# A change to a kernel

A Trainium2 kernel in Tile. Each change is traced through the code before it is run; then its result is given, and at the end why.

## The inputs

From the reference program:

~~~python
D_MODEL = 1024
BATCH = 1
SEQ = 1024
DEPTH = 1
HEAD_DIM = 64
D_A = D_MODEL // 4
D_B = 3 * D_MODEL // 8
D_C = 3 * D_MODEL // 8
D_MIX = D_A + D_B + D_C
N_HEADS_A = D_A // HEAD_DIM
N_BLOCKS_B = D_B // HEAD_DIM
N_HEADS_C = D_C // HEAD_DIM
CHUNK = 128
CONV_B = 4
LRU_C = 8.0
LORA_W = 64
LORA_A = 64
LORA_G = 128
D_FF = 2816
CONV_FF = 3
N_MOD = 6
EPS = 1e-6
LN_EPS = 1e-5
GN_EPS = 64e-5
P_A = 2 * D_A
P_B = 2 * D_B
P_C = 3 * D_C + LORA_W + LORA_A + LORA_G
P_IN = P_A + P_B + P_C
_first_inputs = first_inputs
_narrow_inputs = first_inputs
CHUNK_2 = 64
D_MIX_2 = D_MODEL
S5_WIDTH = D_MIX_2 // 2
S5_GROUP = 16
S5_GROUPS = S5_WIDTH // S5_GROUP
S5_STATE = 64
S5_DT_MIN = 0.001
S5_DT_MAX = 0.1
RET_WIDTH = D_MIX_2 - S5_WIDTH
RET_HEADS = 4
RET_DV = RET_WIDTH // RET_HEADS
RET_DK = RET_DV // 2
D_IN = S5_WIDTH + 2 * RET_HEADS * RET_DK + 2 * RET_WIDTH
CONV_W = 3
ROPE_BASE = 10000.0
DEEPNORM_ALPHA = (2.0 * DEPTH) ** 0.25
DEEPNORM_BETA = (8.0 * DEPTH) ** -0.25
def setup_inputs(seed=0):
    out = dict(first_inputs(seed))
    for name, value in second_inputs(seed + 1).items():
        if name != "x":
            out[name + "_2"] = value
    return out
def setup_inputs(seed=0):
    import zlib
    import numpy as np
    out = dict(_drawn_inputs(seed))
    spreads = {}
    factors = {'rwkv_k_k': 2.694, 's5_lambda_re_2': 3.237, 's5_glu_b_2': 8.0, 's5_out_gain_2': 4.303}
    for name, (base, spread) in spreads.items():
        noise = np.random.default_rng([zlib.crc32(name.encode()), seed]).standard_normal(out[name].shape)
        drawn = base * np.exp(spread * noise) if base else spread * noise
        out[name] = __import__('jax').numpy.asarray(drawn.astype(out[name].dtype))
    for name, factor in factors.items():
        out[name] = (out[name] * factor).astype(out[name].dtype)
    return out
~~~

## The kernel

This version passes the check below. Parts that the changes do not touch are left out, as marked.

~~~python
import math
from contextlib import ExitStack
from itertools import chain
import numpy as np
import concourse.bass as bass
from concourse import mybir
F32 = mybir.dt.float32
F32R = mybir.dt.float32r
AF = mybir.ActivationFunctionType
ALU = mybir.AluOpType
PSUM = bass.MemoryType.PSUM
DRAM = bass.MemoryType.DRAM
P = 128
D = 1024
S = 1024
# ... lines 16 to 22 stand in the diff
DECAY = -math.exp(-0.5)
ALPHA = 2.0 ** 0.25
_PAR = [
    ("c", 8), ("b_mod", 48), ("norm_mix", 8), ("norm_ffn", 8), ("norm_final", 8),
    ("lru_conv_w", 12), ("lru_conv_b", 3), ("lru_b_a", 3), ("lru_b_x", 3), ("lru_lambda", 3),
    ("sgu_ln_g", 2), ("sgu_ln_b", 2), ("rwkv_mu", 11), ("rwkv_w0", 3), ("rwkv_a0", 3),
    ("rwkv_k_k", 3), ("rwkv_k_a", 3), ("rwkv_r_k", 3), ("rwkv_ln_w", 3), ("rwkv_ln_b", 3),
    ("ffn_conv_w", 66), ("ffn_conv_b", 22),
    ("s5_d_2", 4), ("s5_glu_b_2", 4), ("s5_out_gain_2", 4), ("ret_gn_gain_2", 4),
    ("ln1_g_2", 8), ("ln1_b_2", 8), ("ffn_conv_w_2", 66), ("ffn_conv_b_2", 22),
# ... lines 33 to 40 left out
def _constants():
# ... lines 42 to 45 left out
    def put(name, a):
        off[name] = (sum(c.shape[1] for c in cols), a.shape[1])
        cols.append(np.ascontiguousarray(a.astype(f)))
    put("ident", np.eye(P))
    head = (i[:, None] // 64) == (i[None, :] // 64)
    put("ones", np.ones((P, P)))
# ... lines 52 to 59 left out
    blocks = (i[:, None] // 32) == (i[None, :] // 32)
    put("bm", blocks)
# ... lines 62 to 68 left out
    sm = np.ones((P, 64))
    sm[:, 0] = 0.0
    put("scanm", sm)
    put("eps", np.tile(np.array([[EPS, LN_EPS, GN_EPS]]), (P, 1)))
# ... lines 73 to 100 left out
def _down(w):
    out = []
    a = 0
    for gs in GROUPS:
        fw = 1024 // gs
        blk = w[a * P:(a + gs) * P].reshape(gs, P, D // fw, fw).transpose(2, 1, 0, 3)
        out.append(blk.reshape(D // fw, P, 1024))
        a += gs
# ... lines 109 to 112 left out
def layout(inp):
# ... lines 114 to 116 left out
    for n, k in _PAR:
# ... lines 118 to 120 left out
        par.append(a)
# ... lines 122 to 129 left out
    A["w_out"] = _wtiles(np.roll(g["w_out"][0], 384, 0), list(range(8)))
# ... lines 131 to 134 left out
    for n, nm in enumerate(("lru_w_a", "lru_w_x")):
# ... lines 136 to 141 left out
    A["up1"] = _wtiles(g["ffn_w_up"][0], list(range(44)))
    A["down1"] = _down(g["ffn_w_down"][0])
    w = g["w_in_2"][0]
    A["w_in2"] = _wtiles(np.concatenate([w[:, 512:1024], w[:, 1536:], w[:, :512]], 1), list(range(12)))
# ... lines 146 to 149 left out
    st = lambda a, b: np.ascontiguousarray(np.concatenate([a, b], 0))
    lr, li = g["s5_lambda_re_2"][0].T, g["s5_lambda_im_2"][0].T
    dt = np.broadcast_to(g["s5_log_step_2"][0][None, :], (64, 32))
    A["s5lam"] = np.concatenate([st(lr, lr), st(li, li), st(dt, dt)], 1)
    br, bi = (g[n][0].transpose(1, 0, 2).reshape(64, 512) for n in ("s5_b_re_2", "s5_b_im_2"))
    cr, ci = (g[n][0].transpose(2, 0, 1).reshape(64, 512) for n in ("s5_c_re_2", "s5_c_im_2"))
    A["s5b"] = np.concatenate([st(br, bi), st(bi, br)], 1)
    A["s5c"] = np.concatenate([st(cr, ci), st(ci, cr)], 1)
# ... lines 158 to 164 left out
    A["w_out2"] = _wtiles(g["w_out_2"][0], list(range(8)))
    A["up2"] = _wtiles(g["ffn_w_up_2"][0], list(range(44)))
    A["down2"] = _down(g["ffn_w_down_2"][0])
    return A
class K:
    def __init__(self, tc, A, ctx, dbg=None):
        self.tc, self.nc, self.A, self.ctx = tc, tc.nc, A, ctx
        self.dbgs = dbg or {}
        pool = lambda name, bufs=1, **k: ctx.enter_context(tc.tile_pool(name=name, bufs=bufs, **k))
# ... lines 174 to 176 left out
        self.wp = pool("wp", 3)
        self.gp = pool("gp", 5)
# ... lines 179 to 184 left out
        self.con_t = self.cst.tile([P, CONST.shape[1]], F32, name="con")
# ... lines 186 to 191 left out
    def con(self, name):
        o, k = COFF[name]
        return self.con_t[:, o:o + k]
    def small(self, n, name):
        return self.cst.tile([P, n], F32, name=name, tag=name)
    def m2(self, name="m2", w=512, dt=F32):
        return self.mp.tile([P, 528], dt, name=name, tag="m2")[:, 0:w]
# ... lines 199 to 202 left out
    def mt(self, w, name, bufs=2):
        return self.mp.tile([P, w], F32, name=name, tag=name, bufs=bufs)
    def x4(self, n, w=512):
        return self.mp.tile([P, 520], F32, name=f"x4{n}", tag=f"x4{n}", bufs=1)[:, 0:w]
    def ps(self, name="px"):
        return self.px.tile([P, 512], F32, name=name, tag="px")
    def pmm(self, name="pm"):
        return self.pm.tile([P, 512], F32, name=name, tag="pm")
# ... lines 211 to 214 left out
            self.nc.sync.dma_start(self.dbgs[name], ap)
    def load(self, src):
        raw = self.wp.tile([P, 1024], F32, name="wr", tag="wr", bufs=2)
        self.nc.sync.dma_start(raw, src)
        return raw
    def unit(self, src, raw=None):
        nc = self.nc
        raw = self.load(src) if raw is None else raw
        h = self.wp.tile([P, 1024], F32R, name="wh", tag="wh")
        l = self.wp.tile([P, 1024], F32R, name="wl", tag="wl")
        nc.scalar.copy(h, raw)
        nc.vector.tensor_sub(l, raw, h.bitcast(F32))
        return h, l
    def split(self, src):
        nc = self.nc
        h = self.ap.tile([P, T], F32R, name="ah", tag="a")
        l = self.ap.tile([P, T], F32R, name="al", tag="a")
        nc.scalar.copy(h, src)
        nc.vector.tensor_sub(l, src, h.bitcast(F32))
        return h, l
    def mm3(self, ps, w, x, start, stop):
        mm = self.nc.tensor.matmul
        mm(ps, w[1], x[0], start=start, stop=False)
        mm(ps, w[0], x[1], start=False, stop=False)
        mm(ps, w[0], x[0], start=False, stop=stop)
    def gemm(self, u, xs, ps=None):
        ps = self.pmm() if ps is None else ps
        n = len(xs)
        for k, x in enumerate(xs):
            sl = slice(k * P, k * P + P)
            self.mm3(ps, (u[0][:, sl], u[1][:, sl]), x, k == 0, k == n - 1)
        return ps
# ... lines 247 to 267 stand in the diff
        nc = self.nc
        acc = self.gp.tile([P, T], F32, name="sq", tag="sq", bufs=1)
        for k, x in enumerate(tiles):
            if k == 0:
                nc.scalar.square(acc, x)
            else:
                t = self.gp.tile([P, T], F32, name="sqt", tag="cv")
                nc.scalar.square(t, x)
                (eng or nc.vector).tensor_add(acc, acc, t)
        return acc
    def norm_mod(self, tiles, G, SH, rb=None):
        out = []
        rb = self.rstd(self.sumsq(tiles), EPS) if rb is None else rb
        nc = self.nc
        for k, x in enumerate(tiles):
            t = self.gp.tile([P, T], F32, name="nt", tag="cv")
            nc.vector.scalar_tensor_tensor(t, x, G[:, k:k + 1], rb, op0=ALU.mult, op1=ALU.mult)
            h = self.ap.tile([P, T], F32R, name="ah", tag="a")
            l = self.ap.tile([P, T], F32R, name="al", tag="a")
            nc.scalar.activation(h, t, AF.Identity, bias=SH[:, k:k + 1])
            nc.vector.scalar_tensor_tensor(l, t, SH[:, k:k + 1], h.bitcast(F32), op0=ALU.add, op1=ALU.subtract)
            out.append((h, l))
        return out
    def norm_slowly(self, tiles):
        nc = self.nc
        rb = self.rstd(self.sumsq(tiles), EPS)
        yield
        for x in tiles:
            nc.gpsimd.tensor_mul(x, x, rb)
            yield
    def mod_slowly(self, tiles, G, SH, out):
        nc = self.nc
        for k, x in enumerate(tiles):
            nc.gpsimd.tensor_scalar(x, x, G[:, k:k + 1], SH[:, k:k + 1], op0=ALU.mult, op1=ALU.add)
            out.append(self.split(x))
            yield
    def mod_init(self):
# ... lines 305 to 307 left out
        self.mod = self.small(48, "mod")
    def mod_chunk(self, m, new, eng):
        nc = self.nc
        for n in range(2):
            acc = self.gp.tile([P, T], F32, name="macc", tag="cv")
            for k in range(KT):
                r = new("wm")
                (nc.scalar if k % 2 and eng is nc.vector else nc.sync).dma_start(r, self.A["w_mod"][k * P:k * P + P, m * 1024 + n * T:m * 1024 + n * T + T])
                c = self.cact[:, k:k + 1]
                if k == 0:
                    eng.tensor_scalar(acc, r, c, None, op0=ALU.mult)
                elif eng is nc.vector:
                    eng.scalar_tensor_tensor(acc, r, c, acc, op0=ALU.mult, op1=ALU.add)
                else:
                    eng.tensor_scalar(r, r, c, None, op0=ALU.mult)
                    eng.tensor_add(acc, acc, r)
                if k % 2:
                    yield
            ps = self.pmm("mod")
            for f in range(4):
                nc.tensor.matmul(ps[:, f:f + 1], acc[:, f * P:f * P + P], self.con("ones")[:, 0:1], start=True, stop=True)
            o = 8 * m + 4 * n
            nc.vector.tensor_add(self.mod[:, o:o + 4], ps[:, 0:4], self.par("b_mod", o, 4))
            yield
    def gain(self, norm, sc, name):
        g = self.small(8, name)
        self.nc.vector.scalar_tensor_tensor(g, self.mod[:, sc * 8:sc * 8 + 8], 1.0, self.par(norm, 0, 8), op0=ALU.add, op1=ALU.mult)
        return g
    def consts1(self):
# ... lines 337 to 340 left out
        self.state = [self.small(64, f"st{j}") for j in range(3)]
        for j in range(3):
            nc.vector.memset(self.state[j], 0.0)
    def consts0(self):
        nc = self.nc
        self.mu1 = self.small(11, "mu1")
        nc.vector.tensor_scalar(self.mu1, self.par("rwkv_mu", 0, 11), -1.0, 1.0, op0=ALU.mult, op1=ALU.add)
        self.ka1 = self.small(3, "ka1")
        nc.vector.tensor_scalar(self.ka1, self.par("rwkv_k_a", 0, 3), -1.0, 1.0, op0=ALU.mult, op1=ALU.add)
# ... lines 350 to 352 left out
        nc.scalar.activation(a, a, AF.Exp, scale=-1.0)
        nc.scalar.activation(a, a, AF.Ln, bias=1.0)
# ... lines 355 to 364 left out
    def conv(self, ps, taps, bias, tail, half, out):
        nc = self.nc
        n = len(taps)
        nc.scalar.activation(out, ps, AF.Identity, bias=bias, scale=taps[0])
        for d in range(1, n):
            nc.vector.scalar_tensor_tensor(out[:, d:], ps[:, :T - d], taps[d], out[:, d:], op0=ALU.mult, op1=ALU.add)
            if half:
                nc.vector.scalar_tensor_tensor(out[:, 0:d], tail[:, n - 1 - d:n - 1], taps[d], out[:, 0:d], op0=ALU.mult, op1=ALU.add)
        if not half:
            nc.scalar.copy(tail, ps[:, T - n + 1:T])
    def w_in(self, half, hs, pre=()):
# ... lines 376 to 379 left out
        for i, tl in enumerate(WIN_C):
            ps = self.gemm(pre[i] if i < len(pre) else self.unit(A["w_in"][i]), hs)
            o = self.gp.tile([P, T], F32, name="pc", tag="cv")
            j = tl - 10
            nc.scalar.activation(o, ps, AF.Copy, scale=self.mu1[:, j:j + 1])
            mu = self.par("rwkv_mu", j)
            nc.vector.scalar_tensor_tensor(o[:, 1:], ps[:, :T - 1], mu, o[:, 1:], op0=ALU.mult, op1=ALU.add)
            if half:
                nc.vector.scalar_tensor_tensor(o[:, 0:1], self.tail_c[:, j:j + 1], mu, o[:, 0:1], op0=ALU.mult, op1=ALU.add)
            else:
                nc.scalar.copy(self.tail_c[:, j:j + 1], ps[:, T - 1:T])
            nc.sync.dma_start(pd[j], o)
            yield
        uv = [self.unit(A["w_inv"][n]) for n in range(2)]
        for b2 in range(2):
            ps = self.pmm()
            for b in range(2):
                sl = slice((2 * b2 + b) * P, (2 * b2 + b + 1) * P)
# ... lines 398 to 405 left out
            v = self.gp.tile([P, T], F32, name="pv", tag="cv")
# ... lines 407 to 409 left out
        for n in range(2):
            ps = self.gemm(self.unit(A["w_in"][11 + n]), hs)
            u = self.gp.tile([P, T], F32, name="pu", tag="cv")
# ... lines 413 to 415 left out
        for n in range(6):
            ps = self.gemm(self.unit(A["w_in"][13 + n]), hs)
            o = self.gp.tile([P, T], F32, name="pb", tag="cv")
# ... lines 419 to 425 left out
    def take(self, half, j, name, new=None):
        t = (new or self.m2)(name)
        self.nc.sync.dma_start(t, self.pd[half][j])
        return t
    def sgu(self, half, put, new):
# ... lines 431 to 436 left out
        ps = self.ps("rsw")
        for q in range(2):
            for h in range(2):
                nc.tensor.matmul(ps[64 * h:64 * h + 64, q * P:q * P + P], self.con("ones")[:, 0:64], w4[:, 2 * q + h, :], start=True, stop=True)
# ... lines 441 to 444 left out
        for b2 in range(2):
            v = self.take(half, 13 + b2, "sv", new)
            vv = v.rearrange("p (b d) -> p b d", b=2)
            for b in range(2):
                st = self.mt(6, "bst")
# ... lines 450 to 512 left out
    def rwkv(self, half, j, put, new):
# ... lines 514 to 516 left out
        ident = self.con("ident")
# ... lines 518 to 521 left out
        ps = self.ps("lo")
        mm(ps, self.lora[0:64, sl], xwa[0:64], start=True, stop=True)
        nc.scalar.activation(sg, ps, AF.Sigmoid, bias=self.par("rwkv_w0", j))
        a = self.m2("a")
        ps = self.ps("lo")
        mm(ps, self.lora[64:128, sl], xwa[64:128], start=True, stop=True)
        nc.scalar.activation(a, ps, AF.Sigmoid, bias=self.par("rwkv_a0", j))
        rn = self.m2("rn")
        nc.scalar.activation(rn, k, AF.Square, scale=self.par("rwkv_k_k", j))
        ps = self.ps("ss")
# ... lines 532 to 552 left out
        nc.scalar.activation(cm, cm, AF.Exp, scale=DECAY)
# ... lines 554 to 569 left out
        nc.scalar.activation(a, a, AF.Identity, scale=self.par("rwkv_k_a", j), bias=self.ka1[:, j:j + 1])
# ... lines 571 to 628 left out
        ps = self.ps("tv")
# ... lines 630 to 636 left out
        ps = self.ps("ta")
# ... lines 638 to 643 left out
        ps = self.ps("xx")
# ... lines 645 to 653 left out
            ps = self.ps("n1")
# ... lines 655 to 673 left out
        F = [self.m2("F") for _ in range(2)]
# ... lines 675 to 677 left out
        bm = lambda n: self.con(n).rearrange("p (q t) -> p q t", q=4).unsqueeze(1).to_broadcast((P, 4, 4, 32))
        ps = self.ps("n3")
# ... lines 680 to 686 left out
        X = self.mt(256, "X", 4)
        Xv = X.rearrange("p (u t) -> p u t", u=8)
        for s in range(2):
            qs = slice(64 * s + 32, 64 * s + 64)
# ... lines 691 to 693 left out
        for u in range(8):
            for s in range(2):
                a0, a1 = slice(64 * s, 64 * s + 32), slice(64 * s + 32, 64 * s + 64)
                mm(pn[a0, 1, u], Xv[a1, u], TTv[a1, 1, u], start=True, stop=True, tile_position=(64 * s + 32, 64 * s))
        for s in range(2):
            a0 = slice(64 * s, 64 * s + 32)
# ... lines 700 to 702 left out
        W = self.m2("W")
        W3 = W.rearrange("p (u k) -> p u k", u=8)
        for h in range(2):
# ... lines 706 to 709 left out
            nc.scalar.copy(W3[:, 4 * h:4 * h + 4], p4[:, :, 0])
            for s in range(2):
                rs = slice(64 * s, 64 * s + 64)
                for n in range(2):
                    nc.vector.tensor_scalar(UV4[n][rs, :, s, 64 * h:64 * h + 64], p4[rs, h2[n], 1], -1.0, None, op0=ALU.mult)
        yield
        MR, pss = [], [self.ps("mr").rearrange("p (c n k) -> p c n k", c=4, n=2) for _ in range(2)]
        for c in range(4):
            for h in range(2):
                hs_ = slice(64 * h, 64 * h + 64)
                for n in range(2):
                    for s in range(2):
                        rs = slice(64 * s, 64 * s + 64)
                        rhs = M[h][s][rs, c, 64 * s:64 * s + 64] if n else BT4[c // 2][rs, c % 2, s, hs_]
                        mm(pss[s][hs_, c, n], W3[rs, 4 * h + c], rhs, start=True, stop=True)
        for s in range(2):
            m = new("MR").rearrange("p (c n k) -> p c n k", c=4, n=2)
            nc.vector.tensor_sub(m[:, :, 0], self.con("id64").unsqueeze(1).to_broadcast((P, 4, 64)), pss[s][:, :, 0])
            for n in range(2):
                nc.vector.tensor_sub(m[:, h2[n], 1], A4[n][:, :, 3 * s], pss[s][:, h2[n], 1])
            MR.append(m)
# ... lines 731 to 734 left out
        for ch in range(CH):
            c, s = ch // 2, 1 - ch % 2
            ps = self.ps("sc")
            for h in range(2):
                hs_ = slice(64 * h, 64 * h + 64)
# ... lines 740 to 745 left out
        ps = self.ps("oo")
        for ch in range(CH):
            c, s = ch // 2, 1 - ch % 2
            for h in range(2):
                hs_ = slice(64 * h, 64 * h + 64)
# ... lines 751 to 754 left out
        nc.scalar.copy(y, ps)
        t = self.m2("yt")
        nc.scalar.square(t, ps)
        pv = self.ps("gn")
        mm(pv, self.con("hones"), t, start=True, stop=True)
        nc.scalar.activation(t, pv, AF.Sqrt, scale=1.0 / 64, bias=self.eps(GN_EPS))
        nc.vector.reciprocal(t, t)
        nc.vector.tensor_mul(y, y, t)
        nc.scalar.activation(y, y, AF.Identity, scale=self.par("rwkv_ln_w", j), bias=self.par("rwkv_ln_b", j))
# ... lines 764 to 769 left out
    def scan_mask(self):
        if not hasattr(self, "scm"):
            self.scm = self.small(512, "scm")
            self.nc.gpsimd.tensor_copy(self.scm.rearrange("p (c t) -> p c t", c=8),
                                       self.con("scanm").unsqueeze(1).to_broadcast((P, 8, 64)))
        return self.scm
    def mix1(self, half, late=None):
# ... lines 777 to 779 left out
        new = self.m2 if half else self.a2
        rest = chain(self.sgu(half, put, new), self.lru(half, put, new))
        pair = lambda j, new: self.rwkv(half, j, put, new)
        if half:
            yield from chain(pair(0, new), pair(1, new), pair(2, new), rest)
        else:
# ... lines 786 to 788 left out
            while act:
                if n == LATE:
                    act.append(pair(1, self.a2))
                for g in list(act):
                    if next(g, "end") == "end":
                        act.remove(g)
                        if todo:
                            act.append(todo.pop(0))
# ... lines 797 to 809 left out
    def acts(self, name):
        out = []
        for t, here in self.out[name]:
            if not here:
                src = t
                t = self.gp.tile([P, T], F32, name="ya", tag="cv")
                self.nc.sync.dma_start(t, src)
            out.append(self.split(t))
        return out
    def w_out1(self, half, ys, xs):
        nc = self.nc
        for f in range(8):
            ps = self.gemm(self.unit(self.A["w_out"][f]), ys)
            x = self.xp.tile([P, T], F32, name="x", tag="x")
            nc.sync.dma_start(x, self.A["xT"][f, :, half * T:half * T + T])
            nc.vector.scalar_tensor_tensor(x, ps, self.mod[:, 16 + f:17 + f], x, op0=ALU.mult, op1=ALU.add)
            xs.append(x)
            yield
    def ffn(self, blk, half, hs, acc, last=None):
        nc, A = self.nc, self.A
        sfx = "" if blk == 1 else "_2"
        up, down = A[f"up{blk}"], A[f"down{blk}"]
        tails = self.tails.setdefault(blk, self.small(44, f"ft{blk}"))
# ... lines 833 to 858 stand in the diff
                n = first + i
                ps = self.gemm(self.unit(up[n]), hs)
                cv = self.gp.tile([P, T], F32, name="cv", tag="cv")
                taps = [self.par("ffn_conv_w" + sfx, 22 * (2 - d) + n) for d in range(3)]
                self.conv(ps, taps, self.par("ffn_conv_b" + sfx, n), tails[:, 2 * n:2 * n + 2], half, cv)
                nc.scalar.activation(cv, cv, AF.Silu)
                cvs.append(cv)
                yield
            gt = []
            for i in range(gs):
                n = first + i
                ps = self.gemm(self.unit(up[22 + n]), hs)
                nc.vector.tensor_mul(cvs[i], cvs[i], ps)
                gt.append(self.split(cvs[i]))
                yield
            if pend is not None:
                yield from down_group(pend)
            pend = (first, gs, gt)
            first += gs
# ... lines 878 to 897 stand in the diff
        NG = 32
        self.Ed, self.Fd = (self.dram([8, P, 512], n) for n in ("s5E", "s5F"))
        self.Gd = self.dram([P, 4096], "s5G")
        self.tab = self.dram([4, 2, P, 520], "s5t")
        sgn = self.con("sign")
        q = {}
        def sm(name):
            q[name] = self.cst.tile([P, NG], F32, name="s5" + name, tag="s5" + name)
            return q[name]
        lam = self.m2("s5lam", 96)
        nc.sync.dma_start(lam, A["s5lam"])
        lr, li, ls = (lam[:, 32 * n:32 * n + 32] for n in range(3))
        ar, th, mag, kq, sn, sh, cs = (sm(n) for n in ("ar", "th", "mag", "kq", "sn", "sh", "cs"))
        t0, t1 = sm("t0"), sm("t1")
# ... lines 912 to 915 left out
        self.rho = rho = sm("rho")
        nc.scalar.activation(rho, ar, AF.Exp, scale=8.0)
        big = 12582912.0
        nc.vector.tensor_scalar(kq, th, 1.0 / (2 * math.pi), big, op0=ALU.mult, op1=ALU.add)
# ... lines 920 to 923 left out
        for cc in (c1, c2, c3):
            nc.vector.scalar_tensor_tensor(th, kq, -cc, th, op0=ALU.mult, op1=ALU.add)
        nc.scalar.activation(sn, th, AF.Sin)
        nc.scalar.activation(sh, th, AF.Sin, scale=0.5)
        mul(cs, sh, sh)
        nc.vector.tensor_scalar(cs, cs, -2.0, 1.0, op0=ALU.mult, op1=ALU.add)
        br, bi = sm("br"), sm("bi")
        mul(br, mag, cs)
        mul(bi, mag, sn)
        wr, wi, dn = sm("wr"), sm("wi"), sm("dn")
        mul(dn, lr, lr)
        mul(t0, li, li)
        add(dn, dn, t0)
        nc.vector.reciprocal(dn, dn)
# ... lines 938 to 940 left out
        add(wr, wr, t1)
# ... lines 942 to 956 left out
        for k in range(1, 8):
# ... lines 958 to 962 left out
            add(PI[:, :, k], PI[:, :, k], t0)
# ... lines 964 to 981 left out
        for n, t in enumerate((pw, rv, W1, W2, C1, C2)):
# ... lines 983 to 985 left out
    def s5_tables(self):
        nc = self.nc
        t0, t1, cs, sn = self.s5t
        sgn = self.con("sign")
        gmul, gadd, gsub = nc.gpsimd.tensor_mul, nc.gpsimd.tensor_add, nc.gpsimd.tensor_sub
        for _ in range(3):
            gmul(t0, cs, cs)
            gmul(t1, sn, sn)
            gmul(sn, sn, cs)
            gsub(cs, t0, t1)
            nc.gpsimd.tensor_scalar(sn, sn, 2.0, None, op0=ALU.mult)
        for b in range(4):
            gs = slice(8 * b, 8 * b + 8)
            Ct, St = (self.m2("s5tab", 520) for _ in range(2))
            C3, S3 = (t.rearrange("p (g n) -> p g n", g=8) for t in (Ct, St))
            nc.gpsimd.memset(C3[:, :, 0], 1.0)
            nc.gpsimd.memset(S3[:, :, 0], 0.0)
            nc.gpsimd.tensor_copy(C3[:, :, 1], cs[:, gs])
            nc.gpsimd.tensor_copy(S3[:, :, 1], sn[:, gs])
            tq = self.m2("s5tq", 256).rearrange("p (g n) -> p g n", g=8)
            m = 1
            while m < 64:
                cm, sm_ = (t[:, :, m:m + 1].to_broadcast((P, 8, m)) for t in (C3, S3))
                lo, hi = slice(1, m + 1), slice(m + 1, 2 * m + 1)
                gmul(C3[:, :, hi], C3[:, :, lo], cm)
                gmul(tq[:, :, 0:m], S3[:, :, lo], sm_)
                gmul(S3[:, :, hi], S3[:, :, lo], cm)
                gsub(C3[:, :, hi], C3[:, :, hi], tq[:, :, 0:m])
                gmul(tq[:, :, 0:m], C3[:, :, lo], sm_)
                gadd(S3[:, :, hi], S3[:, :, hi], tq[:, :, 0:m])
                m *= 2
            nc.gpsimd.tensor_scalar(St, St, sgn, -1.0, op0=ALU.mult, op1=ALU.mult)
            for n, t in enumerate((Ct, St)):
                nc.gpsimd.dma_start(self.tab[b, n], t)
            yield
    def s5_mats(self):
        nc, A = self.nc, self.A
        gmul, gadd, gsub = nc.gpsimd.tensor_mul, nc.gpsimd.tensor_add, nc.gpsimd.tensor_sub
        mul, add = nc.vector.tensor_mul, nc.vector.tensor_add
# ... lines 1025 to 1027 left out
        ts = []
        for n in range(6):
            t = self.m2("s5m", 528 if n == 2 else 512)
            nc.sync.dma_start(t[:, 0:512], self.s5m[n])
            ts.append(t)
        nc.gpsimd.memset(ts[2][:, 512:528], 0.0)
        (PR, PI), (QR, QI) = p3(ts[0]), p3(ts[1])
        W1p = ts[2]
        W1, W2, C1, C2 = (gc(t) for t in ts[2:])
# ... lines 1037 to 1042 left out
        def make(b):
            gs = slice(4 * b, 4 * b + 4)
            wb = lambda t: t[:, gs].unsqueeze(2).to_broadcast(sh4)
            pb = lambda t: t[:, gs].unsqueeze(3).to_broadcast(sh4)
            E, tmp = self.m2("s5E"), self.m2("s5tmp")
            mul(v4(E), wb(W1), pb(QR))
            mul(v4(tmp), wb(W2), pb(QI))
            add(E, E, tmp)
            F, tmp = self.m2("s5F"), self.m2("s5tmp")
            gmul(v4(F), wb(C1), pb(PR))
            gmul(v4(tmp), wb(C2), pb(PI))
# ... lines 1054 to 1065 left out
                nc.tensor.transpose(ps[:, g * P:g * P + P], E[:, g * P:g * P + P], self.con("ident"))
# ... lines 1067 to 1119 left out
                nc.tensor.transpose(pt[:, i * P:i * P + P], o[:, i * P:i * P + P], self.con("ident"))
# ... lines 1121 to 1149 left out
    def s5(self, half, put):
        nc = self.nc
        mul, add, sub = nc.vector.tensor_mul, nc.vector.tensor_add, nc.vector.tensor_sub
        ys = []
        for b in range(4):
            ld = lambda src, name: (lambda t: (nc.sync.dma_start(t, src), t)[1])(self.m2(name))
            E, F = ([ld(src[2 * b + n], name) for n in range(2)] for src, name in ((self.Ed, "E"), (self.Fd, "F")))
            G = [ld(self.Gd[:, (2 * b + n) * 512:(2 * b + n + 1) * 512], "G") for n in range(2)]
# ... lines 1158 to 1209 left out
            for i in range(4):
                nc.tensor.transpose(ps[:, i * P:i * P + P], yt[:, i * P:i * P + P], self.con("ident"))
            yf = self.x4(b)
            for i in range(2):
                nc.scalar.copy(yf[:, i * 256:i * 256 + 256].rearrange("p (n h l) -> p l h n", n=32, h=4),
                               ps[:, i * 256:i * 256 + 256].rearrange("p (l h n) -> p l h n", l=2, h=4))
            ys.append(yf)
            yield
        sp = []
        for y in ys:
            h, l = self.m2("s5yh", 512, F32R), self.m2("s5yl", 512, F32R)
            nc.scalar.copy(h, y)
            sub(l, y, h.bitcast(F32))
            sp.append((h, l))
        sq = None
        for f2 in range(2):
            u = self.unit(self.A["glu"][f2])
            for f in range(2):
                n = 2 * f2 + f
                ps = self.ps("glu")
                for k in range(4):
                    sl = slice((4 * f + k) * P, (4 * f + k + 1) * P)
                    self.mm3(ps, (u[0][:, sl], u[1][:, sl]), sp[k], k == 0, k == 3)
                z = self.gp.tile([P, T], F32, name="glz", tag="cv")
                nc.scalar.activation(z, ps, AF.Sigmoid, bias=self.par("s5_glu_b_2", n))
                mul(ys[n], ys[n], z)
            yield
        rb = self.rstd(self.sumsq(ys), LN_EPS, 512.0)
        for n in range(4):
            nc.vector.scalar_tensor_tensor(ys[n], ys[n], self.par("s5_out_gain_2", n), rb, op0=ALU.mult, op1=ALU.mult)
            put(n, ys[n])
        yield
    def ret(self, half, put):
        nc = self.nc
        mul, add, sub = nc.vector.tensor_mul, nc.vector.tensor_add, nc.vector.tensor_sub
        mm = nc.tensor.matmul
        pd = self.qd[half]
        ld = lambda src, name: (lambda t: (nc.sync.dma_start(t, src), t)[1])(self.m2(name))
# ... lines 1248 to 1255 left out
        for n in range(4):
# ... lines 1257 to 1261 left out
            add(a1, a1, a2)
            qk.append(a1)
# ... lines 1264 to 1266 left out
        qx = [self.m2("qx") for _ in range(2)]
        for n in range(2):
            mul(v4(qx[n]), v4(q[n]), b4(xi[:, n]))
        kt = [self.m2("kt") for _ in range(2)]
        for n in range(2):
            ps = self.ps("rk")
            for b in range(4):
                nc.tensor.transpose(ps[:, b * P:b * P + P], k[n][:, b * P:b * P + P], self.con("ident"))
# ... lines 1275 to 1277 left out
        for b in range(4):
            v = ld(pd[4 + b], "rv")
            v3 = v.rearrange("p (h e) -> p h e", h=4)
            m = self.mt(4, "rvm")
            nc.vector.reduce_sum(m, v3, axis=mybir.AxisListType.X)
            nc.vector.scalar_tensor_tensor(v3, m.unsqueeze(2).to_broadcast((P, 4, P)), -1.0 / P, v3, op0=ALU.mult, op1=ALU.add)
            vs.append(v)
        RS = [t for _ in range(2) for t in (lambda m: (m[:, 0], m[:, 1]))(self.m2("RS").rearrange("p (b n e) -> p b n e", b=2, n=2))]
        carry = self.retR.rearrange("p (n e) -> p n e", n=2)
        nc.gpsimd.tensor_copy(RS[0], carry)
        for b in range(4):
            ps = self.ps("rr")[:, 0:256].rearrange("p (n e) -> p n e", n=2)
            for n in range(2):
                for h in range(2):
                    hs, hd = slice(64 * h, 64 * h + 64), 2 * n + h
                    mm(ps[hs, n], kt[n][:, b * P + 64 * h:b * P + 64 * h + 64], vs[b][:, hd * P:hd * P + P], start=True, stop=True)
            dst = RS[b + 1] if b < 3 else carry
            for n in range(2):
                nc.vector.scalar_tensor_tensor(dst[:, n], RS[b][:, n], rc[:, 512 + n:513 + n], ps[:, n], op0=ALU.mult, op1=ALU.add)
        yield
        for h in range(4):
            hs, n = slice(64 * (h % 2), 64 * (h % 2) + 64), h // 2
            ps = self.ps("rs")
            for b in range(4):
                bs = slice(b * P, b * P + P)
                mm(ps[:, bs], k[n][hs, bs], q[n][hs, bs], start=True, stop=True)
            sm = self.m2("rsm")
            mul(v4(sm), v4(ps), b4(mask[:, h]))
            ps = self.ps("ro")
            for b in range(4):
                bs = slice(b * P, b * P + P)
                mm(ps[:, bs], vs[b][:, h * P:h * P + P], sm[:, bs], start=True, stop=False)
                mm(ps[:, bs], RS[b][hs, n], qx[n][hs, bs], start=False, stop=True)
            t = self.m2("rq")
            nc.scalar.square(t, ps)
            pv = self.ps("rv")
            mm(pv, self.con("ones"), t, start=True, stop=True)
            nc.scalar.activation(t, pv, AF.Sqrt, scale=1.0 / P, bias=self.eps(LN_EPS))
            nc.vector.reciprocal(t, t)
            nc.vector.scalar_tensor_tensor(t, ps, self.par("ret_gn_gain_2", h), t, op0=ALU.mult, op1=ALU.mult)
            gt = ld(pd[8 + h], "gt")
            mul(t, t, gt)
            put(4 + h, t, h == 3)
            yield
    def mix2(self, half):
        put = self.puts(f"z{half}")
        yield from self.s5(half, put)
        yield from self.ret(half, put)
    def norm_final(self, half, xs, out):
        nc = self.nc
        xd = self.dram([8, P, T], f"xn{half}")
        self.xn = getattr(self, "xn", {})
        self.xn[half] = xd
        rb = self.rstd(self.sumsq(xs), EPS)
        yield
        for k, x in enumerate(xs):
            t = self.gp.tile([P, T], F32, name="nt", tag="cv")
            nc.vector.scalar_tensor_tensor(t, x, self.par("norm_final", k), rb, op0=ALU.mult, op1=ALU.mult)
            nc.sync.dma_start(xd[k], t)
            out.append(self.split(t))
            yield
    def w_out2(self, half, ys, xs):
        nc = self.nc
        for f in range(8):
            ps = self.gemm(self.unit(self.A["w_out2"][f]), ys)
            if half:
                x = self.m2("x2")
            else:
                x = self.xp.tile([P, T], F32, name="x", tag="x")
            nc.sync.dma_start(x, self.xn[half][f])
            nc.vector.scalar_tensor_tensor(x, x, ALPHA, ps, op0=ALU.mult, op1=ALU.add)
            xs.append(x)
            yield
    def layer_norm(self, xs, g, b):
        nc = self.nc
        acc = self.gp.tile([P, T], F32, name="sm", tag="sq", bufs=1)
        nc.vector.tensor_add(acc, xs[0], xs[1])
        for x in xs[2:]:
            nc.vector.tensor_add(acc, acc, x)
        ps = self.ps("mu")
        nc.tensor.matmul(ps, self.con("ones"), acc, start=True, stop=True)
        for x in xs:
            nc.vector.scalar_tensor_tensor(x, ps, -1.0 / 1024, x, op0=ALU.mult, op1=ALU.add)
        rb = self.rstd(self.sumsq(xs), LN_EPS)
        for k, x in enumerate(xs):
            nc.vector.scalar_tensor_tensor(x, x, self.par(g, k), rb, op0=ALU.mult, op1=ALU.mult)
            nc.scalar.activation(x, x, AF.Identity, bias=self.par(b, k))
    def layer_norm_end(self, xs, g, b, ts, out):
# ... lines 1366 to 1408 stand in the diff
    while steps is None or n < steps:
        if next(main, "end") == "end":
            return
        n += 1
        acc += ratio
        while acc >= 1.0:
            acc -= 1.0
            next(fill, "end")
def weaver(*gr):
    acc = [0.0] * (len(gr) // 2)
    while True:
        for n in range(len(acc)):
            acc[n] += gr[2 * n + 1]
            while acc[n] >= 1.0:
                acc[n] -= 1.0
                next(gr[2 * n], None)
        yield
def run(g):
    for _ in g:
        pass
def body(tc, A, out, dbg=None, upto=99):
    with ExitStack() as ctx:
# ... lines 1431 to 1435 left out
        first = k.mod_chunk(1, k.a2, nc.vector)
        weave(first, iter(()), 0, 5)
        x0 = xload(0)
        run(first)
        rb = k.rstd(k.sumsq(x0), EPS)
        for x in x0[N0:]:
            nc.gpsimd.tensor_mul(x, x, rb)
        k.consts0()
        G1 = k.gain("norm_mix", 1, "G1")
        first = k.mod_chunk(0, k.a2, nc.vector)
        weave(first, iter(()), 0, 5)
        pre = [k.load(A["w_in"][n]) for n in range(2)]
        run(first)
        pre = [k.unit(None, pre[0]), pre[1]]
        h0 = k.norm_mod(x0[:N0], G1, k.mod[:, 0:8], rb)
        run(k.mod_slowly(x0[N0:], G1[:, N0:], k.mod[:, N0:8], h0))
        wa = k.w_in(0, h0, [pre[0], k.unit(None, pre[1])])
        weave(wa, iter(()), 0, 3)
        k.consts1()
        k.consts2()
        prep = k.s5_prep()
        mods = chain(*(k.mod_chunk(m, k.x2, nc.gpsimd) for m in (2, 4, 3, 5)))
        h1 = []
        x1 = xload(1)
        n1 = chain(k.norm_slowly(x1), k.mod_slowly(x1, G1, k.mod[:, 0:8], h1))
        weave(wa, weaver(prep, 1.0, n1, 1.2), 1, 8)
        run(prep)
        fill = k.mix1(0)
        weave(wa, weaver(fill, R0, n1, 1.0, mods, R2), 1)
        run(n1)
        weave(k.w_in(1, h1), weaver(fill, R1, mods, R2), 1)
        run(fill)
        run(mods)
        k.dbg("mod", k.mod)
        xa, xb = [], []
        fill = chain(k.mix1(1), k.s5_mats())
        weave(k.w_out1(0, k.acts("y0"), xa), fill, R3)
        G2 = k.gain("norm_ffn", 4, "G2")
        h = k.norm_mod(xa, G2, k.mod[:, 24:32])
        weave(k.ffn(1, 0, h, xa), weaver(fill, R4, k.s5_tables(), 0.1), 1)
        h2a = []
        weave(k.w_out1(1, k.acts("y1"), xb), weaver(k.norm_final(0, xa, h2a), 1.6, fill, R5), 1)
        for n in range(8):
            k.dbg(f"x2_{n}", xa[n])
        h = k.norm_mod(xb, G2, k.mod[:, 24:32])
        weave(k.w_in2(0, h2a), fill, R5)
        run(fill)
        weave(k.ffn(1, 1, h, xb), k.mix2(0), 0.32)
        ya = []
        run(k.w_out2(0, k.acts("z0"), ya))
        for n in range(8):
            k.dbg(f"z0_{n}", k.out["z0"][n][0])
        h2b = []
        run(k.norm_final(1, xb, h2b))
        k.layer_norm(ya, "ln1_g_2", "ln1_b_2")
        for n in range(8):
            k.dbg(f"x3_{n}", ya[n])
        run(k.w_in2(1, h2b))
        h = [k.split(x) for x in ya]
        main = k.ffn(2, 0, h, ya)
        weave(main, k.mix2(1), 0.36, 66 - 6)
        yb = []
        run(k.w_out2(1, k.acts("z1"), yb))
        k.layer_norm(yb, "ln1_g_2", "ln1_b_2")
        run(main)
        h = [k.split(x) for x in yb]
        main = k.ffn(2, 1, h, yb, lambda ts: k.layer_norm_end(yb, "ln2_g_2", "ln2_b_2", ts, out))
        weave(main, iter(()), 0, 8)
        k.layer_norm(ya, "ln2_g_2", "ln2_b_2")
        for n in range(8):
# ... lines 1506 to 1512 stand in the diff
R2 = 1.3
R3 = 1.0
R4 = 0.9
R5 = 1.0
def kernel(**inputs):
    import concourse.bacc as _bacc
    import concourse.tile as _tile
    from concourse import mybir as _mybir
    from concourse.bass_utils import run_bass_kernel_spmd as _run
    nc = _bacc.Bacc("TRN2", target_bir_lowering=False, num_devices=1)
    arrays, A = {}, {}
    for name, a in layout(inputs).items():
        arrays[f"in_{name}_dram"] = a
        A[name] = nc.dram_tensor(f"in_{name}_dram", a.shape, _mybir.dt.from_np(a.dtype), kind="ExternalInput").ap()
    out = nc.dram_tensor("out_0_dram", (D, S), _mybir.dt.float32, kind="ExternalOutput").ap()
    with _tile.TileContext(nc) as tc:
        body(tc, A, out)
    r = _run(nc, [arrays], core_ids=[0])
    return np.ascontiguousarray(r.results[0]["out_0_dram"].T)[None]
~~~

## The check

Each version is built for the chip and then run in the instruction-level simulator with its race detector on. The run must end, and the outputs must be finite and agree with the reference within bounds. A version can fail by a data race, a semaphore race, a deadlock, NaN or inf, wrong values, a read of memory that it has not written, or a refusal by the build. The simulator fills memory that was never written with NaN and refuses most reads of bytes that still belong to an earlier tile. Tile gives a tile its slot at its first write; tiles of one tag take their slots in the order in which the code first writes them, while other ready work may be reordered; a deadlock over slots is found when the kernel is built.

## Change 1, to the kernel above

~~~diff
--- before.py
+++ after.py
@@ -16,7 +16,7 @@
 T = 512
 KT = 8
 FF = 22
-GROUPS = [4, 4, 4, 4, 4, 2]
+GROUPS = [4, 4, 4, 4, 2, 4]
 EPS = 1e-6
 LN_EPS = 1e-5
 GN_EPS = 64e-5
@@ -247,21 +247,20 @@
     def eps(self, eps):
         n = (EPS, LN_EPS, GN_EPS).index(eps)
         return self.con("eps")[:, n:n + 1]
-    def rstd(self, sq, eps, n=1024.0, blocks=4):
+    def rstd(self, sq, eps, n=1024.0, eng=None):
         nc = self.nc
         ps = self.ps("st")
-        for b in range(blocks):
+        for b in range(4):
             nc.tensor.matmul(ps[:, b:b + 1], sq[:, b * P:b * P + P], self.con("ones")[:, 0:1], start=True, stop=True)
         r = self.mt(4, "rs")
-        nc.scalar.activation(r[:, 0:blocks], ps[:, 0:blocks], AF.Sqrt, scale=1.0 / n, bias=self.eps(eps))
-        nc.vector.reciprocal(r[:, 0:blocks], r[:, 0:blocks])
-        W = blocks * P
-        dg = self.gp.tile([P, T], F32, name="dg", tag="cv")[:, 0:W]
-        for b in range(blocks):
-            nc.vector.tensor_scalar(dg[:, b * P:b * P + P], self.con("ident"), r[:, b:b + 1], None, op0=ALU.mult)
-        pb = self.ps("rb")[:, 0:W]
+        nc.scalar.activation(r, ps[:, 0:4], AF.Sqrt, scale=1.0 / n, bias=self.eps(eps))
+        nc.vector.reciprocal(r, r)
+        dg = self.gp.tile([P, T], F32, name="dg", tag="cv")
+        for b in range(4):
+            (eng or nc.vector).tensor_scalar(dg[:, b * P:b * P + P], self.con("ident"), r[:, b:b + 1], None, op0=ALU.mult)
+        pb = self.ps("rb")
         nc.tensor.matmul(pb, self.con("ones"), dg, start=True, stop=True)
-        rb = self.gp.tile([P, T], F32, name="rb", tag="rb", bufs=1)[:, 0:W]
+        rb = self.gp.tile([P, T], F32, name="rb", tag="rb", bufs=1)
         nc.scalar.copy(rb, pb)
         return rb
     def sumsq(self, tiles, eng=None):
@@ -833,26 +832,31 @@
         first = 0
         un = 0
         pend = None
-        def down_group(grp):
+        def down_group(grp, ts=slice(0, T), us=None):
             nonlocal un
             n0, gs, gt = grp
             per = 8 // gs
             for uu in range(gs):
-                u = self.unit(down[un])
-                un += 1
+                u = us[uu] if us else self.unit(down[un + uu])
                 for q in range(per):
                     f = uu * per + q
-                    ps = self.pmm()
+                    ps = self.pmm()[:, ts]
                     for k in range(gs):
                         o = k * per * P + q * P
-                        self.mm3(ps, (u[0][:, o:o + P], u[1][:, o:o + P]), gt[k], k == 0, k == gs - 1)
+                        self.mm3(ps, (u[0][:, o:o + P], u[1][:, o:o + P]), [t[:, ts] for t in gt[k]], k == 0, k == gs - 1)
+                    x = acc[f][:, ts]
                     if blk == 1:
-                        nc.vector.scalar_tensor_tensor(acc[f], ps, self.mod[:, 40 + f:41 + f], acc[f], op0=ALU.mult, op1=ALU.add)
+                        nc.vector.scalar_tensor_tensor(x, ps, self.mod[:, 40 + f:41 + f], x, op0=ALU.mult, op1=ALU.add)
                     elif n0 == 0:
-                        nc.vector.scalar_tensor_tensor(acc[f], acc[f], ALPHA, ps, op0=ALU.mult, op1=ALU.add)
+                        nc.vector.scalar_tensor_tensor(x, x, ALPHA, ps, op0=ALU.mult, op1=ALU.add)
                     else:
-                        nc.vector.tensor_add(acc[f], acc[f], ps)
-                yield
+                        nc.vector.tensor_add(x, x, ps)
+                    if us:
+                        yield
+                if not us:
+                    yield
+            if not us:
+                un += gs
         for gs in GROUPS:
             cvs = []
             for i in range(gs):
@@ -878,20 +882,18 @@
         if last is None:
             yield from down_group(pend)
             return
-        _, gs, gt = pend
         us = [self.unit(down[un + uu]) for uu in range(gs)]
-        per = 8 // gs
-        for n in range(2):
-            ts = slice(n * T // 2, n * T // 2 + T // 2)
-            for f in range(8):
-                u = us[f // per]
-                ps = self.pmm()[:, 0:T // 2]
-                for k in range(gs):
-                    o = k * per * P + (f % per) * P
-                    self.mm3(ps, (u[0][:, o:o + P], u[1][:, o:o + P]), [t[:, ts] for t in gt[k]], k == 0, k == gs - 1)
-                nc.vector.tensor_add(acc[f][:, ts], acc[f][:, ts], ps)
-            last(ts)
-            yield
+        halves = [slice(0, T // 2), slice(T // 2, T)]
+        end = iter(())
+        for ts in halves:
+            new = last(ts)
+            for _ in down_group(pend, ts, us):
+                next(new)
+                next(end, None)
+                yield
+            run(end)
+            end = new
+        run(end)
     def s5_prep(self):
         nc, A = self.nc, self.A
         mul, add, sub = nc.vector.tensor_mul, nc.vector.tensor_add, nc.vector.tensor_sub
@@ -1366,43 +1368,56 @@
         nc = self.nc
         W = T // 2
         xs = [x[:, ts] for x in xs]
-        V, G = nc.vector, nc.gpsimd
-        def total(ts):
-            acc = []
-            for eng, part in ((V, ts[:NV]), (G, ts[NV:])):
-                if len(part) > 1:
-                    a = self.m2("sum", W)
-                    eng.tensor_add(a, part[0], part[1])
-                    for t in part[2:]:
-                        eng.tensor_add(a, a, t)
-                    acc.append(a)
-                else:
-                    acc += part
-            if len(acc) > 1:
-                V.tensor_add(acc[0], acc[0], acc[1])
-            return acc[0]
+        acc = self.m2("sm", W)
+        for k in range(8):
+            if k == 1:
+                nc.gpsimd.tensor_add(acc, xs[0], xs[1])
+            elif k:
+                nc.gpsimd.tensor_add(acc, acc, xs[k])
+            yield
+        yield
         ps = self.ps("mu")[:, 0:W]
-        nc.tensor.matmul(ps, self.con("ones"), total(xs), start=True, stop=True)
-        m = self.m2("m", W)
-        nc.scalar.activation(m, ps, AF.Copy, scale=-1.0 / 1024)
-        sq = []
+        nc.tensor.matmul(ps, self.con("ones"), acc, start=True, stop=True)
+        sums = [None, None]
         for k, x in enumerate(xs):
-            if k < NV:
-                V.scalar_tensor_tensor(x, ps, -1.0 / 1024, x, op0=ALU.mult, op1=ALU.add)
+            nc.vector.scalar_tensor_tensor(x, ps, -1.0 / 1024, x, op0=ALU.mult, op1=ALU.add)
+            sq = self.m2("sqt", W)
+            nc.scalar.square(sq, x)
+            n = k % 2
+            if sums[n] is None:
+                sums[n] = sq
             else:
-                G.tensor_add(x, x, m)
-            sq.append(self.m2("sqt", W))
-            nc.scalar.square(sq[k], x)
-        acc = total(sq)
-        rb = self.rstd(acc, LN_EPS, blocks=2)
+                (nc.vector, nc.gpsimd)[n].tensor_add(sums[n], sums[n], sq)
+            if k % 3 == 2:
+                yield
+        yield
+        st = self.ps("st")
+        for c in range(2):
+            for n in range(2):
+                nc.tensor.matmul(st[:, c:c + 1], sums[n][:, c * P:c * P + P], self.con("ones")[:, 0:1], start=n == 0, stop=n == 1)
+        r = self.mt(4, "rs")[:, 0:2]
+        nc.scalar.activation(r, st[:, 0:2], AF.Sqrt, scale=1.0 / 1024, bias=self.eps(LN_EPS))
+        nc.vector.reciprocal(r, r)
+        dg = self.m2("dg", W)
+        for c in range(2):
+            nc.vector.tensor_scalar(dg[:, c * P:c * P + P], self.con("ident"), r[:, c:c + 1], None, op0=ALU.mult)
+        yield
+        rb = self.ps("rb")[:, 0:W]
+        nc.tensor.matmul(rb, self.con("ones"), dg, start=True, stop=True)
+        t = self.m2("rb", W)
+        nc.scalar.copy(t, rb)
+        rb = t
+        yield
         for k, x in enumerate(xs):
-            if k < NV:
+            if k % 4 < 3:
                 nc.vector.scalar_tensor_tensor(x, x, self.par(g, k), rb, op0=ALU.mult, op1=ALU.mult)
                 nc.scalar.activation(x, x, AF.Identity, bias=self.par(b, k))
             else:
                 nc.gpsimd.tensor_mul(x, x, rb)
                 nc.scalar.activation(x, x, AF.Identity, scale=self.par(g, k), bias=self.par(b, k))
             nc.sync.dma_start(out[k * P:k * P + P, T + ts.start:T + ts.stop], x)
+            if k % 4 == 3:
+                yield
 def weave(main, fill, ratio, steps=None):
     acc = 0.0
     n = 0
@@ -1506,7 +1521,6 @@
             nc.sync.dma_start(out[n * P:n * P + P, 0:T], ya[n])
         run(main)
 N0 = 3
-NV = 5
 LATE = 10
 R0 = 2.4
 R1 = 2.0
~~~

### Trace

1. The hunks, in order.
   - `GROUPS` becomes `[4, 4, 4, 4, 2, 4]`. This touches the host layout `_down`, the loops of `ffn`, and the final group's size.
   - `rstd` loses `blocks` and gains `eng`. It touches tags `rs`, `cv`, `rb` and the `px` PSUM tiles "st" and "rb".
   - `down_group` gains `ts` and `us`, indexes `down[un + uu]`, and moves the advance of `un` to its end.
   - The tail of `ffn` with `last` calls `down_group(pend, ts, us)` per half and interleaves the generators `new` and `end`. It touches tags `wh`, `wl`, `pm`, `a`.
   - `layer_norm_end` becomes a generator. It touches tag `m2`, the `px` tiles "mu", "st", "rb", and tag `rs`.
   - `NV` is removed.

2. Does the host layout follow the new `GROUPS`? `_down` walks the groups with `a += gs`. For gs = 4, `fw = 256` gives 4 blocks; for gs = 2, `fw = 512` gives 2 blocks. The block counts are 4, 4, 4, 4, 2, 4, so there are 22 units.
   - In the kernel `per = 8 // gs` is 2 or 4, and `o = k * per * P + q * P` equals `k * fw + q * 128`.
   - For gs = 4, k = 3, q = 1, o = 896 and the slice ends at 1024. For gs = 2, k = 1, q = 3, o is also 896.
   - Layout and indices agree.

3. Does `un` stay right when it advances only at the end? Each non-last group runs through `yield from down_group(pend)`, which finishes `un += gs` before returning.
   - The starts are 0, 4, 8, 12, 16; after the group of 2, `un` is 18.
   - The tail reads `down[18]` to `down[21]`, using the loop variable `gs`, which is 4 from the last group and matches `pend`.
   - With `us` given, `un` is neither read nor moved. The indices hold.

4. Does the constant `66 - 6` in `weave(main, k.mix2(1), 0.36, 66 - 6)` still fit? The yields are 44 for the up halves plus 22 for the down units, making 66. The final two groups formerly had 4 + 2 down yields and now have 2 + 4. Sixty steps still end after all up work, so the constant holds.

5. `rstd`: no printed call still passes `blocks`. The fixed four blocks match the T = 512 callers `norm_mod`, `norm_slowly`, `norm_final`, `s5`, `layer_norm` and `body`. `(eng or nc.vector)` is VectorE in all of them. The hunk closes.

6. Next is the tail:
   `us = [self.unit(down[un + uu]) for uu in range(gs)]`.
   With gs = 4, four calls of `unit` run before any matmul that uses their results. Each call takes
   `h = self.wp.tile([P, 1024], F32R, name="wh", tag="wh")` and the same for `wl`.
   The pool is `self.wp = pool("wp", 3)`, and neither tile passes `bufs`, so each tag has three slots. Only `wr` names its own count, 2. The old final group had gs = 2 and so held two pairs. Is a fourth slot needed before the first is free?

7. Who reads `us[0]`? `for ts in halves` runs `down_group(pend, ts, us)` twice, and in each pass `u = us[uu] if us else ...` takes uu = 0, 1, 2, 3.
   - Half 0 reads `us[0]` for f = 0, 1; `us[1]` for f = 2, 3; `us[2]` for f = 4, 5; `us[3]` for f = 6, 7.
   - Half 1 reads them again in the same order, so the last accessors of `us[0]` are the matmuls of half 1, f = 0 and 1.
   - A slot is released only after every accessor of its tile. Slots 0, 1 and 2 of `wh` go to `us[0]`, `us[1]` and `us[2]`. The first write of `us[3]`, `nc.scalar.copy(h, raw)`, must wait until one is released.
   - All three are still read in half 1, so that wait cannot end before half 1's matmuls run.

8. Can half 1's f = 0 matmuls be moved ahead of half 0's f = 6? Ready work may be reordered, and their operands (`us[0]` and the second column half of `gt`) do not depend on `us[3]`.
   - Their output, however, is `ps = self.pmm()[:, ts]`, a tile of tag `pm`. `pmm` always uses that tag, and tiles of one tag are first written in the code's order.
   - Half 0's f = 6 tile comes before half 1's f = 0 tile, and its first write is `mm(ps, w[1], x[0], start=start, stop=False)` with `w[1]` the low part of `us[3]`.
   - So half 1's f = 0 tile cannot be first written until half 0's f = 6 matmul has run.

9. The cycle is closed:
   - the `wh` and `wl` of `us[3]` need a slot, hence the last read of `us[0]`, `us[1]` or `us[2]` in half 1;
   - half 1's first matmul needs its `pm` tile, which must follow half 0's f = 6 tile;
   - half 0's f = 6 matmul needs the `wl` of `us[3]`, and the later ones its `wh`.

   The number of `pm` slots, in lines left out, does not matter: the order within the tag is enough. Older `wh` holders from earlier groups do not change the count, since even with all of them released only three slots exist for four living tiles.

10. Is this branch reached? `body` passes a `last` lambda in `main = k.ffn(2, 1, h, yb, lambda ts: ...)`, weaves 8 steps, and then calls `run(main)`. So the tail is emitted once. In the other `ffn` calls `last is None`; there each unit is made and used inside one `uu` trip, so three slots suffice.

11. The generator handshake: `down_group` with `us` yields after each f, eight times per half. `next(new)` then advances `layer_norm_end` through its first loop, which yields eight times.
   - At k = 1 it adds `xs[0]` and `xs[1]`, both updated by f = 0 and 1; at k = 7 it adds `xs[7]` after f = 7.
   - Each half makes only eight `next(new)` calls and the generator has further yields, so StopIteration does not occur there. `run(end)` finishes the remainder.

12. `layer_norm_end`, second part: `st` is accumulated per column with `start=n == 0, stop=n == 1`, and column 0's pair ends before column 1 starts. The Trainium skill's PSUM page says a first matmul clears the bits of the whole bank but not the data, so column 0's finished sum survives.
   - `sums[0]` collects even tiles and `sums[1]` odd tiles, each first written by `nc.scalar.square`.
   - The GpSimd operands `acc`, `xs`, `sums[1]`, `sq` and the copied `rb` all come from SBUF tiles, so the ban on GpSimd in PSUM is kept.
   - The slot count of `m2` is in a line left out. This part shows no fault of its own.

13. Weighing: the layout, counters, handshake and sums close. The tail does not. It needs four live `wh` and `wl` tiles from three slots, and the order within tag `pm` stops half 1 from freeing one early. This holds on every schedule and comes before any value is produced, so the forecast is a slot deadlock found while the kernel is built.

Verdict before the run: it deadlocks (chance of passing: 3 in 100).

### Result

The version deadlocked.

~~~text
DeadlockException: Deadlock detected!
Tile wh_21166 (needed by I-21168, InstTensorCopy from kernel.py::225) is waiting for a slot of tag 'wh' (without tag= or offset=, a tile's tag is its name) of pool 'wp' (bufs=3); all of that tag's slots are held by wh_21148, wh_21154, wh_21160.
If the tiles on a line above must be live at the same time, raise bufs= for their tag or give some of them another tag.
  line 1542, in kernel: with _tile.TileContext(nc) as tc:
~~~

## Trying a fix

Steps 6 to 9 found this: `wh_21166` is the high part of `us[3]`, refused while `wh_21148`, `wh_21154` and `wh_21160` hold the three slots. The `GROUPS` line set it off. A final group of two fits without new space or repeated loads.

~~~diff
--- before.py
+++ after.py
@@ -17,5 +17,5 @@
 KT = 8
 FF = 22
-GROUPS = [4, 4, 4, 4, 2, 4]
+GROUPS = [4, 4, 4, 4, 4, 2]
 EPS = 1e-6
 LN_EPS = 1e-5
~~~

The tail now keeps two `wh` and two `wl` tiles over both halves, within three slots each. `un` is 20 there, so it reads `down[20]` and `down[21]`, and `per` is 4, which still gives eight yields per half. `_down` follows the same list. No space is added. The remaining risk is a fault hidden in the interleaved `layer_norm_end`, in the order or slots of its `m2` and `px` tiles; its sums and handshake close. Chance of passing: 90 in 100.

The patched version passed the check.

The run confirms that with the final group back at two units the kernel builds and agrees with the reference, interleaved `layer_norm_end` included; the patched version was not run on a chip. The patch cures the fault by removing the need for a fourth slot of `wh` and of `wl`. It gives up one part of the change, the new order in `GROUPS`, so a final group of four, which deadlocks with three slots, stays untested with four. No other place needs mending.

## Why change 1 failed

The deciding rules are that tiles of one tag are first written in the code's order, which the check states, and that a slot is released only after the last access to its tile, set against three slots for each of `wh` and `wl` in the code. Before the change the final group was of two units, so the same list `us`, also read in both halves, kept two pairs alive and left one slot of each tag over.

On a chip. The build stops while the instructions are being ordered, so no program exists and nothing reaches a chip.

The trace in hindsight. Steps 6 to 9 decided it, and the message confirms their count, with `wh` the tag that blocks.

The timing in step 11 holds on a recount: the first `next` on `new` runs k = 0 after f = 0, so k = 7 follows f = 7.

Step 12 left the `m2` count open, its pool size being in a left-out line. The failing run does not settle it; the patched version passed with the same `m2` tiles in `layer_norm_end`, so no second fault over those slots showed.

To carry over. When a change, even the mere reordering of a size list, alters how many tiles of one tag are live at once, count those tiles against the `bufs` of their tag, and check whether a later pass that reads them again delays their release.
